# A change to a kernel

A Trainium2 kernel in Tile. Each change is traced through the code before it is run; then its result is given, and at the end why.

## The inputs

From the reference program:

~~~python
D_MODEL = 1024
BATCH = 1
SEQ = 1024
DEPTH = 1
CTX_LEN = 256
GRID_W = 64
EPS = 1e-6
N_MOD = 6
A_WIDTH = D_MODEL
A_GROUPS = 8
A_GROUP_DIM = A_WIDTH // A_GROUPS
A_CHUNK = 128
B_HEADS = 4
B_DK = D_MODEL // 2 // B_HEADS
B_DV = D_MODEL // B_HEADS
B_QK_WIDTH = B_HEADS * B_DK
B_V_WIDTH = B_HEADS * B_DV
GATE_RANK = 16
GATE_TEMP = 16.0
GLA_CHUNK = 64
D_FF = ((8 * D_MODEL // 3 + 255) // 256) * 256
IN_SIZES = (A_WIDTH, A_WIDTH, B_QK_WIDTH, B_QK_WIDTH, B_V_WIDTH, B_V_WIDTH,
            GATE_RANK, GATE_RANK, D_MODEL, D_MODEL)
kernel_name = "hybrid_gmlp_gla_diffusion_block"
_first_inputs = setup_inputs
_narrow_inputs = setup_inputs
~~~

The reference program's inputs, by name, type and shape:

~~~text
x: float32 [1, 1024, 1024]
c: float32 [1, 1024]
ctx: float32 [1, 256, 1024]
c_ctx: float32 [1024]
w_ada: float32 [1, 1024, 6144]
b_ada: float32 [1, 6144]
norm1_g: float32 [1, 1024]
w_in: float32 [1, 1024, 7200]
ln_v_g: float32 [1, 1024]
ln_v_b: float32 [1, 1024]
w_spatial: float32 [1, 8, 128, 128]
b_spatial: float32 [1, 8, 128]
w_alpha_f: float32 [1, 16, 512]
b_alpha_f: float32 [1, 512]
w_alpha_b: float32 [1, 16, 512]
b_alpha_b: float32 [1, 512]
gla_norm_g: float32 [1, 1024]
w_branch_a: float32 [1, 1024, 1024]
w_branch_b: float32 [1, 1024, 1024]
w_out: float32 [1, 1024, 1024]
norm2_g: float32 [1, 1024]
w_ffn_in: float32 [1, 1024, 5632]
w_ffn_out: float32 [1, 2816, 1024]
final_norm_g: float32 [1024]
~~~

## The kernel

This version passes the check below. Parts that the changes do not touch are left out, as marked.

~~~python
import itertools
from contextlib import ExitStack
import concourse.bass as bass
import concourse.tile as tile
from concourse import mybir
from concourse.masks import make_identity
from concourse._compat import with_exitstack
F32 = mybir.dt.float32
F32R = mybir.dt.float32r
U32 = mybir.dt.uint32
AF = mybir.ActivationFunctionType
ALU = mybir.AluOpType
AX = mybir.AxisListType
PSUM = bass.MemoryType.PSUM
P = 128
T = 1024
TC = 256
D = 1024
KT = D // P
NT = T // P
NTC = TC // P
HEADS = 4
DV = 256
EPS = 1e-6
C_U, C_V, C_Q, C_K, C_VV, C_R, C_AF, C_GA, C_GB = 0, 1024, 2048, 2560, 3072, 4096, 5120, 5152, 6176
DFF = 2816
NF = DFF // P
@with_exitstack
def block_kernel(
# ... lines 30 to 35 left out
    w_ada,
    b_ada,
    norm1_g,
    w_in,
# ... lines 40 to 56 left out
):
    nc = tc.nc
    x, ctx_in, out = x[0], ctx_in[0], out[0]
    w_ada, w_in, w_spatial = w_ada[0], w_in[0], w_spatial[0]
    w_branch_a, w_branch_b, w_out = w_branch_a[0], w_branch_b[0], w_out[0]
    w_ffn_in, w_ffn_out = w_ffn_in[0], w_ffn_out[0]
    cst = ctx.enter_context(tc.tile_pool(name="cst", bufs=1))
    slots = ctx.enter_context(tc.tile_pool(name="slots", bufs=40))
# ... lines 65 to 67 left out
    small = scope.enter_context(tc.tile_pool(name="small", bufs=2))
    def next_small(name):
        nonlocal small
        scope.close()
        small = scope.enter_context(tc.tile_pool(name=name, bufs=2, reuse_waits="tile"))
    dram = ctx.enter_context(tc.tile_pool(name="dram", bufs=1, space=bass.MemoryType.DRAM))
    psm = ctx.enter_context(tc.tile_pool(name="psm", bufs=4, space=PSUM))
    psg = ctx.enter_context(tc.tile_pool(name="psg", bufs=4, space=PSUM))
    uid = [0]
    def nm(s):
        uid[0] += 1
        return f"{s}_{uid[0]}"
    def slot(shape, dt=F32):
        return slots.tile(shape, dt, tag="s", name=nm("s"))
    def bank(shape=(P, 512)):
        return psm.tile(list(shape), F32, tag="m", name=nm("m"))
    def gbank(shape=(P, 512)):
        return psg.tile(list(shape), F32, tag="g", name=nm("g"))
    def f(ap):
        return ap.bitcast(F32)
    ident = cst.tile([P, P], F32, name="ident")
    make_identity(nc, ident)
    prow_c = cst.tile([16, P], F32, name="prow_c")
    nc.sync.dma_start(prow_c[0:8, :], c[0].rearrange("(k p) -> k p", p=P))
    nc.sync.dma_start(prow_c[8:16, :], c_ctx.rearrange("(k p) -> k p", p=P))
    prow = cst.tile([64, P], F32, name="prow")
    vecs = [(norm1_g[0], 8), (norm2_g[0], 8), (ln_v_g[0], 8), (ln_v_b[0], 8), (gla_norm_g[0], 8), (b_alpha_f[0], 4), (b_alpha_b[0], 4), (b_ada[0, 0:2048], 16)]
    r0 = 0
    for ap, n in vecs:
        nc.scalar.dma_start(prow[r0:r0 + n, :], ap.rearrange("(k p) -> k p", p=P))
        r0 += n
    ones = cst.tile([P, P], F32, name="ones")
    nc.vector.memset(ones, 1.0)
    nhalf = cst.tile([P, 8], F32, name="nhalf")
    nc.vector.memset(nhalf, -0.5)
    mtmp = slot([P, 2, P])
    mask_up = cst.tile([P, P], U32, name="mask_up")
    mask_lo = cst.tile([P, P], U32, name="mask_lo")
    nc.gpsimd.affine_select(out=mtmp[:, 0, :], in_=ones, pattern=[[1, P]], compare_op=ALU.is_ge, fill=0.0, base=0, channel_multiplier=-1)
    nc.gpsimd.affine_select(out=mtmp[:, 1, :], in_=ones, pattern=[[-1, P]], compare_op=ALU.is_ge, fill=0.0, base=0, channel_multiplier=1)
    nc.vector.tensor_copy(mask_up, mtmp[:, 0, :])
    nc.vector.tensor_copy(mask_lo, mtmp[:, 1, :])
    gab = slot([P, KT, 32])
    nc.gpsimd.dma_start(gab, w_in[:, C_AF:C_AF + 32].rearrange("(k p) f -> p k f", p=P))
    wg = slot([P, 512])
    nc.gpsimd.memset(wg, 0.0)
    for d, wa in enumerate((w_alpha_f[0], w_alpha_b[0])):
        for q in range(3):
            nc.gpsimd.dma_start(wg[64 * d + 16 * q:64 * d + 16 * q + 16, :], wa)
    wsc = slot([P, 2, 512], F32R)
    wgt, scanm = wsc[:, 0, :], wsc[:, 1, :]
    sm = slot([P, 512])
    nc.gpsimd.memset(sm, 1.0)
    nc.gpsimd.memset(sm.rearrange("p (c t) -> p c t", t=64)[:, :, 0:1], 0.0)
    nc.gpsimd.tensor_copy(scanm, sm)
    attzt = slot([P, 2, 512])
    nc.gpsimd.memset(attzt, 0.0)
    attz = [attzt[:, i, :] for i in range(2)]
    last_pe = [None]
    def pe(ins):
        if last_pe[0] is not None:
            tc.add_manual_dep(ins.ins, last_pe[0].name, mybir.DependencyInfo(mybir.DependencyClass.NoSync, mybir.DependencyReason.DATA), reason="pe")
        last_pe[0] = ins.ins
        return ins
    pinned = [True]
    def mm(ins):
        return pe(ins) if pinned[0] else ins
    ptp = gbank()
    mm(nc.tensor.transpose(ptp[:, :16], prow_c, ident[:16, :16]))
    cs = cst.tile([P, KT, 2], F32, name="cs")
    for i in range(2):
# ... lines 139 to 144 stand in the diff
    nc.vector.tensor_copy(pcol, ptp[:, :64])
    n1c, n2c, lngc, lnbc, glac = (pcol[:, 8 * i:8 * i + 8] for i in range(5))
    bac = (pcol[:, 40:44], pcol[:, 44:48])
    bsh, bsc = pcol[:, 48:56], pcol[:, 56:64]
    nc.vector.tensor_scalar(bsc, bsc, 1.0, None, op0=ALU.add)
    def rstd_of(ss, n, width):
        r = small.tile([P, 8], F32, tag="rstd", name=nm("rstd"), bufs=6)
# ... lines 152 to 165 stand in the diff
        pt = gbank()
        for i, k in enumerate(ks):
            for j, xt in enumerate(xn_tiles):
                mm(nc.tensor.transpose(pt[:, i * n + j * P:i * n + (j + 1) * P], xt[:, k * P:(k + 1) * P], ident))
        return modulate(pt, ks, n, dst, scale, shift, flip)
    def modulate(pt, ks, n, dst, scale, shift, flip):
        for i, k in enumerate(ks):
            src, hi_ap, lo_ap = pt[:, i * n:(i + 1) * n], dst(0, k), dst(1, k)
            raw = small.tile([P, 512], F32, tag="raw", name=nm("raw"), bufs=4)
            act = nc.scalar.activation(hi_ap, src, AF.Identity, bias=shift(k), scale=scale(k))
            dve = nc.vector.tensor_scalar(raw[:, :n], src, scale(k), shift(k), op0=ALU.mult, op1=ALU.add)
            (nc.gpsimd if flip(k) else nc.vector).tensor_sub(lo_ap, raw[:, :n], f(hi_ap))
        return act.ins, dve.ins
    class Fm:
        def __init__(self, halves=2):
            self.t = [[[] for _ in range(KT // 2)] for _ in range(2)]
            for _ in range(halves):
                self.more()
        def more(self):
            for part in range(2):
                for k in range(KT // 2):
                    self.t[part][k].append(slot([P, 2, 512], F32R))
        def get(self, part, k, t0, n):
            h, o = divmod(t0, 512)
            return self.t[part][k // 2][h][:, k % 2, o:o + n]
    hc = [[slot([P, 4, TC], F32R) for _ in range(2)] for _ in range(2)]
    def hc_get(part, k, t0, n):
        return hc[part][k // 4][:, k % 4, t0:t0 + n]
    def split_w(raw, shape, pool=None):
        if pool is None:
            hi = wspl.tile(shape, F32R, tag="w", name=nm("whi"))
            lo = wspl.tile(shape, F32R, tag="w", name=nm("wlo"))
        else:
            hi, lo = slot(shape, F32R), slot(shape, F32R)
        nc.scalar.copy(hi, raw)
        nc.vector.tensor_sub(lo, raw, f(hi))
        return hi, lo
    def raw_w(shape):
        return wraw.tile(shape, F32, tag="r", name=nm("wr"))
    first = [None]
    def load_in_order(dst, src):
        if first[0] is None:
            first[0] = nc.sync.dma_start(dst, src).ins
        else:
            with tc.issue_after(first[0]):
                first[0] = nc.sync.dma_start(dst, src).ins
    def load_w(dst, src):
        if pinned[0]:
            load_in_order(dst, src)
        else:
            with tc.issue_after(first[0]):
                nc.sync.dma_start(dst, src)
    def load_fm(w, c0):
        raw = raw_w([P, KT, P])
        load_w(raw, w[:, c0:c0 + P].rearrange("(k p) f -> p k f", p=P))
        return split_w(raw, [P, KT, P])
    PASS = ((0, 0), (0, 1), (1, 0))
    def mm_fm(ps, ws, get, t0, n, nk=KT):
        for k in range(nk):
            for i, (a, b) in enumerate(PASS):
                mm(nc.tensor.matmul(ps, ws[a][:, k, :], get(b, k, t0, n), start=k == 0 and i == 0, stop=k == nk - 1 and i == 2))
    def tm_unit(w, c0, get, nt, evac):
        banks = [bank((P, 2, 256)) for _ in range(nt // 2)]
        for kh in range(2):
            raw = raw_w([P, 4, 256])
            load_w(raw, w[kh * 512:(kh + 1) * 512, c0:c0 + 256].rearrange("(k p) f -> p k f", p=P))
            ws = split_w(raw, [P, 4, 256])
            for tp, ps in enumerate(banks):
                for j in range(2):
                    for k in range(4):
                        for i, (a, b) in enumerate(PASS):
                            mm(nc.tensor.matmul(
                                ps[:, j, :], get(b, 4 * kh + k, (2 * tp + j) * P, P), ws[a][:, k, :],
                                start=kh == 0 and j == 0 and k == 0 and i == 0, stop=kh == 1 and k == 3 and i == 2, skip_group_check=True,
                            ))
                if kh == 1:
                    evac(ps, tp)
    def fm_unit(w, c0, get, evac, halves=(0, 1), ws=None):
        ws = ws or load_fm(w, c0)
        for h in halves:
            ps = bank()
            mm_fm(ps, ws, get, h * 512, 512)
            evac(ps, h)
        return ws
    def rows_of(src, n):
        tiles = []
        for t in range(n):
            xt = slot([P, D])
# ... lines 254 to 296 stand in the diff
            sl = slice(64 * d + 32, 64 * d + 64)
            nc.vector.tensor_sub(dst[sl], ps[sl], f(dst[sl]))
    msk = small.tile([P, 2, 2], F32, tag="msk", name="msk", bufs=1)
    for d in range(2):
        nc.vector.tensor_reduce(msk[:, 0, d:d + 1], ident[:, 64 * d + 16:64 * d + 32], axis=AX.X, op=ALU.add)
    nc.vector.tensor_add(msk[:, 0, 0:1], msk[:, 0, 0:1], msk[:, 0, 1:2])
    nc.vector.tensor_scalar(msk[:, 1, 0:1], msk[:, 0, 0:1], -1.0, 1.0, op0=ALU.mult, op1=ALU.add)
    wgh = slot([P, 512], F32R)
    nc.scalar.copy(wgh, wg)
    nc.vector.tensor_sub(wg, wg, f(wgh))
    nc.vector.tensor_scalar(wgh, f(wgh), msk[:, 1, 0:1], None, op0=ALU.mult)
# ... lines 308 to 315 stand in the diff
                for j, xt in enumerate(xc):
# ... lines 317 to 376 stand in the diff
        mm_fm(ps, gws, hT.get, h * 512, 512)
        aft_evac(aft[:, h * 512:(h + 1) * 512], ps)
        if h == 0:
            lat_groups(4, 4)
    pinned[0] = False
    def log_gates(d, pieces):
        tmp, gt = slot([P, T]), slot([P, T])
        for h, rhs, o in pieces:
            n = rhs.shape[-1]
            ps = gbank()
            bcol = bac[d][:, h:h + 1]
            nc.tensor.matmul(ps[:, :n], wgt[64 * d:64 * d + 64, h * P:(h + 1) * P], rhs[64 * d:64 * d + 64], start=True, stop=True)
            nc.scalar.activation(tmp[:, o:o + n], ps[:, :n], AF.Abs, bias=bcol)
            nc.vector.tensor_scalar(gt[:, o:o + n], ps[:, :n], bcol, 0.0, op0=ALU.add, op1=ALU.min)
        nc.scalar.activation(tmp, tmp, AF.Exp, scale=-1.0)
        nc.scalar.activation(tmp, tmp, AF.Ln, bias=1.0)
        nc.vector.tensor_sub(gt, gt, tmp)
        e = tmp
        s = 1 if d == 0 else -1
        for o in (0, 512):
            nc.vector.tensor_tensor_scan(e[:, o:o + 512][:, ::s], f(scanm), gt[:, o:o + 512][:, ::s], 0.0, op0=ALU.mult, op1=ALU.add)
        lt = small.tile([P, T // 64], F32, tag="lt", name=nm("lt"), bufs=4)
        nc.vector.tensor_copy(lt, e.rearrange("p (c t) -> p c t", t=64)[:, :, 63 if d == 0 else 0])
        return e, gt, lt
    def gates(d, pieces):
        e, gt, lt = log_gates(d, pieces)
        e4 = e.rearrange("p (s c t) -> p s c t", c=2, t=64)[:, :, d, :]
        l2 = lt.rearrange("p (s c) -> p s c", c=2)[:, :, d]
        nc.vector.tensor_sub(e4, e4, l2.unsqueeze(2).to_broadcast([P, NT, 64]))
        nc.scalar.activation(gt, e, AF.Exp, scale=1.0 / 16)
        nc.scalar.activation(e, e, AF.Exp, scale=-1.0 / 16)
        return lt, gt, e
    def kv_products(kmat, sls, vs):
        ptr = gbank()
        kt = small.tile([P, 2, P], F32, tag="kt", name=nm("kt"), bufs=2)
        for j, sl in enumerate(sls):
            nc.tensor.transpose(ptr[:, j * P:(j + 1) * P], kmat[:, sl], ident)
        nc.scalar.copy(kt[:, :len(sls), :], ptr[:, :P * len(sls)])
        pkv = gbank((P, 2, DV))
        for j, vt in enumerate(vs):
            nc.tensor.matmul(pkv[:, j, :], kt[:, j, :], vt, start=j == 0, stop=True, skip_group_check=True)
        return pkv
    def seq(n):
        return slice(n * P, (n + 1) * P)
    def proj(name, n=8):
        return [dram.tile([P, T], F32, name=f"{name}{i}", tag=f"{name}{i}") for i in range(n)]
    bd = proj("bd")
    def head_gates(h):
        eqs, eks, dec = [], [], []
        for d in range(2):
            lt, eq, ek = gates(d, [(h, aft[:, o:o + 512], o) for o in (0, 512)])
            eqs.append(eq)
            eks.append(ek)
# ... lines 430 to 432 left out
            nc.scalar.activation(dc, dc, AF.Exp, scale=1.0 / 16)
            dec.append(dc)
        return eqs, eks, dec
    def head_products(h, eqs, eks):
        def times(es, scale):
            def evac(ps, hf):
                for e in es:
                    sl = e[:, hf * 512:(hf + 1) * 512]
                    nc.vector.scalar_tensor_tensor(sl, ps, scale, sl, op0=ALU.mult, op1=ALU.mult)
            return evac
        v = [slot([P, 4, DV]) for _ in range(2)]
        tm_unit(w_in, C_VV + h * DV, hT.get, NT, lambda ps, tp: nc.scalar.copy(v[tp // 2][:, 2 * (tp % 2):2 * (tp % 2) + 2, :], ps))
        fm_unit(w_in, C_K + h * P, hT.get, times(eks, 1.0))
        fm_unit(w_in, C_Q + h * P, hT.get, times(eqs, float(P) ** -0.5))
        return v
    def head(h, qq, kk, dec, v, between):
# ... lines 449 to 451 left out
        def in_order(emit):
            if last[0] is None:
                last[0] = emit().ins
            else:
                with tc.issue_after(last[0]):
                    last[0] = emit().ins
        store = [[slot([P, 4, DV]) for _ in range(2)] for _ in range(2)]
        def mst(d, n):
            return store[d][n // 4][:, n % 4, :]
        for d in range(2):
            n = (NT - 1) * d
            nc.vector.tensor_scalar(mst(d, n), sctx[h // 2][:, h % 2, d, :], dec[d][:, NT - 1:NT], None, op0=ALU.mult)
# ... lines 464 to 466 left out
        def keys_T(d, ns):
            ptr = gbank()
            kt = small.tile([P, 2, P], F32, tag="kt", name=nm("kt"), bufs=2)
            def emit():
                for j, n in enumerate(ns):
                    r = nc.tensor.transpose(ptr[:, j * P:(j + 1) * P], kk[d][:, seq(n)], ident)
                return r
            in_order(emit)
            nc.scalar.copy(kt[:, :len(ns), :], ptr[:, :P * len(ns)])
            return kt
        def advance(d, ns, kt):
            pkv = gbank((P, 2, DV))
            def emit():
                for j, n in enumerate(ns):
                    r = nc.tensor.matmul(pkv[:, j, :], kt[:, j, :], vt(n), start=j == 0, stop=True, skip_group_check=True)
                return r
            in_order(emit)
            for j, n in enumerate(ns):
                n2 = n + 1 - 2 * d
                t = small.tile([P, DV], F32, tag="nst", name=nm("nst"), bufs=3)
                nc.vector.tensor_add(t, pkv[:, j, :], mst(d, n))
                nc.vector.tensor_scalar(mst(d, n2), t, dec[d][:, min(n, n2):min(n, n2) + 1], None, op0=ALU.mult)
        kts = []
        for i in range(len(groups) + 1):
            if i < len(groups):
                kts.append(keys_T(*groups[i]))
# ... lines 493 to 495 left out
        rb = [slot([P, T]) for _ in range(2)]
        def scores(hf):
            for d, mask in ((0, mask_up), (1, mask_lo)):
                pa = gbank((P, 4, P))
                def emit():
                    for j in range(4):
                        sl = seq(4 * hf + j)
                        r = nc.tensor.matmul(pa[:, j, :], kk[d][:, sl], qq[d][:, sl], start=j == 0, stop=True, skip_group_check=True)
                    return r
                in_order(emit)
                nc.vector.copy_predicated(
                    out=attz[d].rearrange("p (s i) -> p s i", i=P), mask=mask.unsqueeze(1).to_broadcast([P, 4, P]), data=pa
                )
            att = small.tile([P, 4, P], F32, tag="raw", name=nm("att"), bufs=4)
            nc.vector.tensor_add(att.rearrange("p s i -> p (s i)"), attz[0], attz[1])
            return att
        def outputs(jp, att):
            po = gbank((P, 2, DV))
            def emit():
                for j in range(2):
                    n = 2 * jp + j
                    nc.tensor.matmul(po[:, j, :], qq[1][:, seq(n)], mst(1, n), start=j == 0, stop=False, skip_group_check=True)
                    nc.tensor.matmul(po[:, j, :], qq[0][:, seq(n)], mst(0, n), start=False, stop=False, skip_group_check=True)
                for j in range(2):
                    n = 2 * jp + j
                    r = nc.tensor.matmul(po[:, j, :], att[:, n % 4, :], vt(n), start=False, stop=True, skip_group_check=True)
                return r
            in_order(emit)
            on = small.tile([P, 2, DV], F32, tag="raw", name=nm("on"), bufs=4)
# ... lines 525 to 527 left out
            r = rstd_of(ss, 2, DV)
            for j in range(2):
                nc.scalar.activation(on[:, j, :], po[:, j, :], AF.Copy, scale=r[:, j:j + 1])
            return on
        def outputs_T(jp, on):
            pt = gbank((P, 2, DV))
            def emit():
                for fo in range(2):
                    for j in range(2):
                        r = nc.tensor.transpose(pt[:, fo, j * P:(j + 1) * P], on[:, j, fo * P:(fo + 1) * P], ident)
                return r
            in_order(emit)
            for fo in range(2):
                nc.vector.tensor_scalar(rb[fo][:, 2 * jp * P:2 * (jp + 1) * P], pt[:, fo, :], glac[:, 2 * h + fo:2 * h + fo + 1], None, op0=ALU.mult)
        atts = [scores(0), scores(1)]
        ons = []
        for jp in range(5):
            if jp < 4:
                ons.append(outputs(jp, atts[jp // 2]))
# ... lines 547 to 550 left out
    ev_bufs, banks = 7, (bank, gbank)
    def parts_of(raw, shape=(P, 2, 512)):
        hi, lo = slot(list(shape), F32R), slot(list(shape), F32R)
        nc.scalar.copy(hi, raw)
        nc.vector.tensor_sub(lo, raw, f(hi))
        return hi, lo
    def combined(op, xs, ys, eng):
        out = []
        for i, (a, b) in enumerate(zip(xs, ys)):
            o = slot([P, 2, 512])
            getattr(eng[i], op)(o, a, b)
            out.append(o)
# ... lines 563 to 565 left out
    def block_T(blk, xns, t, get_bank, scale, shift):
        for j in range(2):
            blk[j][t] = [slot([P, 2, 512]) for _ in range(2)]
        for k in range(KT):
            pt = get_bank()
            for i in range(4):
                pe(nc.tensor.transpose(pt[:, i * P:(i + 1) * P], xns[i][:, k * P:(k + 1) * P], ident))
            dst = blk[k // 4][t][(k % 4) // 2][:, k % 2, :]
            if k % 2:
                nc.vector.tensor_scalar(dst, pt, scale(k), shift(k), op0=ALU.mult, op1=ALU.add)
            else:
                nc.scalar.activation(dst, pt, AF.Identity, bias=shift(k), scale=scale(k))
    def first_operands(op, blk):
        op["B11"], op["B21"] = moving(blk[0][0]), moving(blk[1][0])
    def other_operands(op, blk, after):
# ... lines 581 to 586 left out
        after()
# ... lines 588 to 590 left out
    def weights(w, cols):
        got = []
        for c0 in cols:
            t = raw_w([P, KT, P])
            nc.sync.dma_start(t, w[:, c0:c0 + P].rearrange("(k p) f -> p k f", p=P))
            got.append(t)
        return got
    def weights_a(va):
        hi, lo = split_w(va, [P, KT, P])
        return {"A11": (hi[:, 0:4, :], lo[:, 0:4, :]), "A12": (hi[:, 4:8, :], lo[:, 4:8, :])}
    def weights_s(va, ga, ops, eng):
# ... lines 602 to 605 left out
        eng.tensor_add(s14[:, 0], s32[:, 1], a11)
        eng.tensor_sub(s14[:, 1], a12, s32[:, 1])
        for t, names in ((s32, ("S3", "S2")), (s14, ("S1", "S4"))):
            hi, lo = parts_of(t, (P, 2, 4, P))
            for i, name in enumerate(names):
                ops[name] = hi[:, i], lo[:, i]
        both = slot([P, 2, 4, P], F32R)
        nc.scalar.copy(both[:, 0], a22)
        nc.vector.tensor_sub(both[:, 1], a22, f(both[:, 0]))
        ops["A22"] = both[:, 0], both[:, 1]
    def product(ps, wts, mov, start):
        for k in range(4):
            for i, (a, b) in enumerate(PASS):
                pe(nc.tensor.matmul(ps, wts[a][:, k, :], mov[k // 2][b][:, k % 2, :], start=start and k == 0 and i == 0, stop=k == 3 and i == 2, skip_group_check=True))
    def tmp(s):
        return small.tile([P, 512], F32, tag="ev", name=nm(s), bufs=ev_bufs)
    def ahead_1(q, op, get_bank):
        q["A"] = get_bank()
        product(q["A"], q["ops"]["A11"], op["B11"], True)
        if q.get("p1") is None:
            q["p1"] = tmp("p1")
        nc.scalar.copy(q["p1"], q["A"])
    def ahead_2(q, op):
        product(q["A"], q["ops"]["A12"], op["B21"], False)
    def others(q, op, sink, mid=None):
# ... lines 631 to 633 left out
        nc.scalar.copy(q7, X)
# ... lines 635 to 649 left out
    def early_quads(op, todo, at, get_bank, p1s=None, between=None):
        pair = [{"ops": weights_a(*weights(todo[at + i][0], todo[at + i][1][:1])), "p1": p1s[i] if p1s else None} for i in range(2)]
# ... lines 652 to 658 left out
    def run_quads(op, todo, quads, hook=None):
        for fi, (w, cols, sink) in enumerate(todo):
# ... lines 661 to 670 left out
    def half(t):
        return slice((t - 1) * 512, t * 512)
    def four():
        t = [slot([P, 2, 512]) for _ in range(2)]
        return [t[i // 2][:, i % 2, :] for i in range(4)]
    def wide(w, c0, op, sink, hook):
        sums = [slot([P, 2, 512]) for _ in range(2)]
        def load(i, j, kp):
            t = raw_w([P, 2, 512])
# ... lines 680 to 682 left out
        def operand(name, kp):
# ... lines 684 to 700 left out
            return split_w(t, [P, 2, 512])
        def product4(banks, name, mov, start, side=()):
            side = list(side)
            for kp in range(2):
                wts = operand(name, kp)
                for tt in range(4):
                    for kk in range(2):
                        for i, (a, b) in enumerate(PASS):
                            pe(nc.tensor.matmul(banks[tt], op[mov][kp][b][:, kk, tt * P:(tt + 1) * P], wts[a][:, kk, :], start=start and kp == 0 and kk == 0 and i == 0, stop=kp == 1 and kk == 1 and i == 2, skip_group_check=True))
# ... lines 710 to 715 left out
        A, X = [gbank() for _ in range(4)], [bank() for _ in range(4)]
        product4(A, "A11", "B11", True)
        p1 = four()
        product4(X, "S3", "T3", True, each(lambda tt: nc.scalar.copy(p1[tt], A[tt])))
        q7 = four()
        product4(A, "A12", "B21", False, each(lambda tt: nc.scalar.copy(q7[tt], X[tt])))
        product4(X, "S2", "T2", False, each(lambda tt: sink(1, 1, tt, A[tt])))
        u3 = four()
        Y = [gbank() for _ in range(4)]
# ... lines 725 to 741 left out
    def h_raw(j, t):
        out = []
        for hi, lo in h_moving(j, t):
            o = slot([P, 2, 512])
            nc.vector.tensor_add(o, f(hi), f(lo))
            out.append(o)
        return out
    def in_place(op, dst, xs, ys):
        for d, a, b in zip(dst, xs, ys):
# ... lines 751 to 756 left out
    def h_others(op, b22, b12, after):
# ... lines 758 to 761 left out
        after()
# ... lines 763 to 767 left out
    vd = dram.tile([P, NT, D], F32, name="vd", tag="vd")
    def to_dram(dst, func):
        def sink(r, c, src):
            t = tmp("c11") if (r, c) == (1, 1) else src
            nc.scalar.activation(t, src, func)
            nc.sync.dma_start(dst[r - 1][:, half(c)], t)
# ... lines 774 to 782 left out
    todo = []
    for c0, dst, func in ((C_GB, gbd, AF.Sigmoid), (C_U, ud, AF.Gelu), (C_R, rd, None), (C_GA, gad, AF.Sigmoid)):
        for i in range(0, 8, 2):
            todo.append((w_in, (c0 + i * P, c0 + (i + 1) * P), to_dram(dst[i:i + 2], func) if func else times_b(i)))
    h_op = {"B11": h_moving(0, 0), "B21": h_moving(1, 0), "B22": h_moving(1, 1)}
    def ada_cols(chunk, dst):
        acc = slot([P, D])
        nc.vector.memset(acc, 0.0)
        nc.gpsimd.dma_start(acc[0:1, :], b_ada[0:1, chunk * D:(chunk + 1) * D])
        for k in range(KT):
            w = slot([P, D])
            nc.sync.dma_start(w, w_ada[k * P:(k + 1) * P, chunk * D:(chunk + 1) * D])
            nc.vector.scalar_tensor_tensor(acc, w, cs[:, k, 0:1], acc, op0=ALU.mult, op1=ALU.add)
            yield
        for hf in range(2):
            pb = gbank((P, 4, P))
            nc.tensor.matmul(pb, ones, acc[:, hf * 512:(hf + 1) * 512], start=True, stop=True)
            t = small.tile([P, 4, P], F32, tag="raw", name=nm("adat"), bufs=4)
            nc.vector.tensor_mul(t, pb, ident.unsqueeze(1).to_broadcast([P, 4, P]))
            nc.vector.tensor_reduce(dst[:, 4 * hf:4 * hf + 4], t, axis=AX.X, op=ALU.add)
    mods = [cst.tile([P, 8], F32, name=f"mod{i}") for i in range(4)]
    ada = (step for i in range(4) for step in ada_cols(2 + i, mods[i]))
    ahead = head_gates(0)
    sctx = [slot([P, 2, 2, DV]) for _ in range(2)]
    for d in range(2):
        ek, _, lt = log_gates(d, [(h, aftc, h * TC) for h in range(HEADS)])
# ... lines 809 to 813 left out
        nc.vector.tensor_sub(ek3, left.unsqueeze(2).to_broadcast([P, 2 * NT, 64]), ek3)
        nc.scalar.activation(ek, ek, AF.Exp, scale=1.0 / 16)
        nc.vector.tensor_mul(ek, ek, kc.rearrange("p h t -> p (h t)"))
        dc = small.tile([P, HEADS], F32, tag="dcc", name=nm("dcc"))
        nc.scalar.activation(dc, t2[:, :, d].rearrange("p (h n) -> p h n", n=NTC)[:, :, 1 - d], AF.Exp, scale=1.0 / 16)
        order = (0, 1) if d == 0 else (1, 0)
        for h in range(HEADS):
            pkv = kv_products(ek, [seq(2 * h + n) for n in order], [vc[n][:, h, :] for n in order])
            m = small.tile([P, DV], F32, tag="nst", name=nm("nst"), bufs=3)
            nc.vector.tensor_scalar(m, pkv[:, 0, :], dc[:, h:h + 1], None, op0=ALU.mult)
            nc.vector.tensor_add(sctx[h // 2][:, h % 2, d, :], m, pkv[:, 1, :])
    v = head_products(0, *ahead[:2])
    quads, sums, p1s = [], [], []
    for h in range(HEADS):
        now, ahead = ahead, None
        def between():
            if h + 1 < HEADS:
                global_next.append(head_gates(h + 1))
                return
            p1s.extend(four())
            for at in range(0, 4, 2):
                quads.extend(early_quads(h_op, todo, at, bank, p1s[at:at + 2]))
            sums.extend(h_first(h_op))
            global_next.append(None)
        global_next = []
        head(h, *now, v, between)
        ahead = global_next[0]
        if ahead:
            v = head_products(h + 1, *ahead[:2])
            [next(ada, None) for _ in range(11)]
    p1t = slot([P, 2, 512])
    quads.extend(early_quads(h_op, todo, 4, gbank, [p1t[:, i, :] for i in range(2)]))
    h_others(h_op, *sums, lambda: weights_s(*weights(*todo[0][:2]), quads[0]["ops"], nc.vector))
    def split_act(raw):
        hi, lo = slot([P, T], F32R), slot([P, T], F32R)
        nc.scalar.copy(hi, raw)
        nc.vector.tensor_sub(lo, raw, f(hi))
        return hi, lo
    def act_get(lst):
        return lambda part, k, t0, n: lst[k][part][:, t0:t0 + n]
    def row_of(col):
        row = slot([P, D])
        for hf in range(2):
            pb = gbank((P, 4, P))
            for j in range(4):
                k = 4 * hf + j
                nc.tensor.matmul(pb[:, j, :], col[:, k:k + 1].to_broadcast([P, P]), ident, start=j == 0, stop=True, skip_group_check=True)
            nc.vector.tensor_copy(row[:, hf * 512:(hf + 1) * 512], pb.rearrange("p j i -> p (j i)"))
        return row
    next_small("small_h")
    run_quads(h_op, todo, quads)
    KH = NF // 2
    lh, rh = slice(0, 512), slice(512, 1024)
    wsum = [{n: dram.tile([P, 512], F32, name=f"ws{n}{k}", tag=f"ws{n}{k}") for n in ("T1", "T2", "T3", "T4")} for k in range(KH)]
    def weight_sums():
        for k in range(KH):
            top, low = slot([P, D]), slot([P, D])
# ... lines 871 to 879 left out
            yield
    wsums = weight_sums()
    stats = cst.tile([P, NT, 2, 6], F32, name="bst")
# ... lines 883 to 888 left out
    wide(w_in, C_V, h_op, v_sink, lambda p: p in ("S3", "A12", "S2", "S1") and next(wsums, None))
    next_small("small_g")
    def row512(name):
        return small.tile([P, 512], F32, tag="raw", name=nm(name), bufs=7)
    bs = []
    for fo in range(KT):
        t = slot([P, T])
        nc.sync.dma_start(t, rd[fo])
        bs.append(split_act(t))
# ... lines 898 to 900 left out
    for hf in range(2):
        pt = gbank((P, 4, P))
        for j in range(4):
            nc.tensor.transpose(pt[:, j, :], wsp[:, 4 * hf + j, :], ident)
        nc.scalar.copy(wspT[:, 4 * hf:4 * hf + 4, :], pt)
    bsp = slot([P, 8, P])
    nc.gpsimd.dma_start(bsp.rearrange("p g q -> p (g q)"), b_spatial[0].rearrange("g q -> (g q)").partition_broadcast(P))
    for hf in range(2):
        pb = gbank((P, 4, P))
        nc.tensor.matmul(pb, ones, wspT[:, 4 * hf:4 * hf + 4, :], start=True, stop=True)
        for j in range(4):
            g = 4 * hf + j
            nc.vector.scalar_tensor_tensor(bsp[:, g, :], pb[:, j, :], lnbc[:, g:g + 1], bsp[:, g, :], op0=ALU.mult, op1=ALU.add)
# ... lines 914 to 918 left out
    nc.vector.scalar_tensor_tensor(shift, mv[:, :, 0], -1.0, rv, op0=ALU.mult, op1=ALU.mult)
    nxt = load_fm(w_branch_b, 0)
    ybd, as_, vg = proj("ybd"), [], None
    def mix(g):
        nonlocal vg
        if g % 2 == 0:
            vg = [slot([P, 4, 256]) for _ in range(2)]
            for hf in range(2):
                nc.sync.dma_start(vg[hf], vd[:, 4 * hf:4 * hf + 4, g * P:(g + 2) * P])
            for tt in range(NT):
                t = vg[tt // 4][:, tt % 4, :]
                if tt % 2:
                    nc.scalar.activation(t, t, AF.Identity, bias=shift[:, tt:tt + 1], scale=rv[:, tt:tt + 1])
                else:
                    nc.vector.tensor_scalar(t, t, mv[:, tt, 0:1], rv[:, tt:tt + 1], op0=ALU.subtract, op1=ALU.mult)
        u = slot([P, T])
        nc.sync.dma_start(u, ud[g])
        for hf in range(2):
            sl = slice(hf * 512, (hf + 1) * 512)
            pm = gbank((P, 4, P))
            for j in range(4):
                nc.tensor.matmul(pm[:, j, :], vg[hf][:, j, (g % 2) * P:(g % 2) * P + P], wspT[:, g, :], start=j == 0, stop=True, skip_group_check=True)
            mx = row512("mx").rearrange("p (s i) -> p s i", i=P)
            nc.vector.scalar_tensor_tensor(mx, pm, lngc[:, g:g + 1], bsp[:, g, :].unsqueeze(1).to_broadcast([P, 4, P]), op0=ALU.mult, op1=ALU.add)
            nc.vector.tensor_mul(u[:, sl], u[:, sl], mx.rearrange("p s i -> p (s i)"))
        as_.append(split_act(u))
    for fo in range(KT):
        def evac(ps, hf):
            sl = slice(hf * 512, (hf + 1) * 512)
            t = row512("sgb")
            nc.sync.dma_start(t, gbd[fo][:, sl])
            nc.vector.tensor_mul(t, ps, t)
            nc.sync.dma_start(ybd[fo][:, sl], t)
        ws, nxt = nxt, load_fm(*((w_branch_b, (fo + 1) * P) if fo + 1 < KT else (w_branch_a, 0)))
        fm_unit(w_branch_b, fo * P, act_get(bs), evac, ws=ws)
        mix(fo)
    def out_weights(n):
        cols = slice(n * 512, (n + 1) * 512)
        parts = []
        for kp in range(KT // 2):
            raw = raw_w([P, 2, 512])
            nc.sync.dma_start(raw, w_out[kp * 256:(kp + 1) * 256, cols].rearrange("(k p) f -> p k f", p=P))
            parts.append(split_w(raw, [P, 2, 512], pool=True))
        return parts
    yF = Fm()
    for fo in range(KT):
        def evac(ps, hf):
            sl = slice(hf * 512, (hf + 1) * 512)
            t, yb = row512("sga"), row512("yb")
            nc.sync.dma_start(t, gad[fo][:, sl])
            nc.sync.dma_start(yb, ybd[fo][:, sl])
            nc.vector.tensor_mul(t, ps, t)
            nc.vector.tensor_add(t, t, yb)
            hi, lo = (yF.get(part, fo, hf * 512, 512) for part in range(2))
            nc.scalar.copy(hi, t)
            nc.vector.tensor_sub(lo, t, f(hi))
        ws, nxt = nxt, load_fm(w_branch_a, (fo + 1) * P) if fo + 1 < KT else None
        fm_unit(w_branch_a, fo * P, act_get(as_), evac, ws=ws)
        next(wsums, None)
        if fo + 2 == KT:
            wo = out_weights(0)
    for _ in wsums:
        pass
# ... lines 982 to 985 left out
    x2d = [dram.tile([P, D], F32, name=f"x2d{tt}", tag=f"x2d{tt}") for tt in range(NT)]
    x2, xns = [], []
    def project(n, tt, wo):
        cols = slice(n * 512, (n + 1) * 512)
        if n == 0:
            xt = slot([P, D])
            nc.sync.dma_start(xt, x[tt * P:(tt + 1) * P, :])
            x2.append(xt)
        xt = x2[tt]
        ps = bank()
        for k in range(KT):
            for i, (a, b) in enumerate(PASS):
                pe(nc.tensor.matmul(ps, yF.get(b, k, tt * P, P), wo[k // 2][a][:, k % 2, :], start=k == 0 and i == 0, stop=k == KT - 1 and i == 2))
        t = row512("g1p")
        nc.vector.tensor_mul(t, ps, g1r[:, cols])
        nc.vector.tensor_add(xt[:, cols], xt[:, cols], t)
        if n == 1:
            xn = slot([P, D])
            rms_scaled(xt, xn)
            xns.append(xn)
            nc.sync.dma_start(x2d[tt], xt)
# ... lines 1007 to 1013 left out
    block_T(f_blk, xns[:4], 0, gbank, f_scale, f_shift)
# ... lines 1015 to 1018 left out
    ev_bufs, banks = 6, (gbank, bank)
    actd = [dram.tile([P, T], F32, name=f"actd{fi}", tag=f"actd{fi}") for fi in range(NF)]
    sk = [slot([P, 2, 512]) for _ in range(KH // 2 + 1)]
# ... lines 1022 to 1026 left out
    def raw_tile(*srcs):
        nraw[0] += 1
        t = raw_w([P, 2, 512]) if nraw[0] % 2 else wspl.tile([P, 2, 512], F32, tag="w", name=nm("wr2"))
        for i, src in enumerate(srcs):
            nc.sync.dma_start(t[:, i, :], src)
        return t
    def operands(name, k):
# ... lines 1034 to 1039 left out
        if name == "P7":
# ... lines 1041 to 1043 left out
            nc.scalar.copy(s, t[:, 0, :])
        elif name == "P6":
            t = raw_tile(act_q(k2, 1), wsum[k]["T2"])
            nc.vector.tensor_sub(t[:, 0, :], t[:, 0, :], s)
            nc.scalar.copy(s, t[:, 0, :])
# ... lines 1049 to 1057 left out
    def prepared(name):
        t = operands(name, 0)
        for k in range(KH):
            t, now = operands(name, k + 1) if k + 1 < KH else None, t
            yield parts_of(now)
    gen, early = prepared("P1"), []
    def act_sink(fi):
        keep = {}
        def sink(r, c, src):
# ... lines 1067 to 1069 left out
            if (3 - r, c) in keep:
                dst = keep[2, 1] if c == 1 else keep[1, 2]
                nc.vector.tensor_mul(dst, keep[1, c], keep[2, c])
                nc.sync.dma_start(actd[fi][:, half(c)], dst)
        return sink
    def f_hook(fi):
        nonlocal g2r
        if fi == NF - 1:
            g2r = row_of(g2)
            early.append(next(gen))
    g2r = None
    todo = [(w_ffn_in, (fi * P, DFF + fi * P), act_sink(fi)) for fi in range(NF)]
    quads = early_quads(f_op, todo, 0, gbank, None, lambda: block_T(f_blk, xns[4:], 1, bank, f_scale, f_shift))
    quads += early_quads(f_op, todo, 2, gbank)
    other_operands(f_op, f_blk, lambda: weights_s(*weights(*todo[0][:2]), quads[0]["ops"], nc.vector))
    run_quads(f_op, todo, quads, f_hook)
    def quarter(gen, banks, start, side=(), per=2):
        side = list(side)
        for k, o in enumerate(gen):
# ... lines 1089 to 1097 left out
    def residual(tt):
        xt = slot([P, D])
# ... lines 1100 to 1105 left out
    def finish(tt):
        xt = fin[tt]
# ... lines 1108 to 1172 left out
def kernel(**inputs):
# ... lines 1174 to 1180 left out
    for name in _INS:
        a = _np.ascontiguousarray(inputs[name])
        arrays[f"in_{name}_dram"] = a
        args.append(nc.dram_tensor(f"in_{name}_dram", a.shape, _mybir.dt.from_np(a.dtype), kind="ExternalInput").ap())
    for i, (shape, dtype) in enumerate(_OUTS):
        dt = _mybir.dt.from_np(_np.dtype(dtype))
        args.append(nc.dram_tensor(f"out_{i}_dram", shape, dt, kind="ExternalOutput").ap())
# ... lines 1188 to 1192 left out
~~~

## The check

Each version is built for the chip and then run in the instruction-level simulator with its race detector on. The run must end, and the outputs must be finite and agree with the reference within bounds. A version can fail by a data race, a semaphore race, a deadlock, NaN or inf, wrong values, a read of memory that it has not written, or a refusal by the build. The simulator fills memory that was never written with NaN and refuses most reads of bytes that still belong to an earlier tile. Tile gives a tile its slot at its first write; tiles of one tag take their slots in the order in which the code first writes them, while other ready work may be reordered; a deadlock over slots is found when the kernel is built.

## Change 1, to the kernel above

~~~diff
--- before.py
+++ after.py
@@ -139,6 +139,9 @@
         act_silu = nc.scalar.activation(cs[:, :, i], ptp[:, 8 * i:8 * i + 8], AF.Silu)
     with tc.issue_after(act_silu.ins):
         nc.scalar.preload_act_table_set("natural_log_exp_and_others")
+    cs4 = cst.tile([P, KT, 4], F32R, name="cs4")
+    nc.vector.tensor_copy(cs4[:, :, 0:2], cs)
+    nc.vector.tensor_sub(cs4[:, :, 2:4], cs, f(cs4[:, :, 0:2]))
     pcol = cst.tile([P, 64], F32, name="pcol")
     ptp = gbank()
     mm(nc.tensor.transpose(ptp[:, :64], prow, ident[:64, :64]))
@@ -152,14 +155,16 @@
         nc.vector.tensor_scalar(r[:, :n], ss, 1.0 / width, EPS, op0=ALU.mult, op1=ALU.add)
         nc.gpsimd.tensor_tensor(r[:, :n], r[:, :n], nhalf[:, :n], op=ALU.pow)
         return r
-    scaled = [None]
-    def rms_scaled(xt, dst=None):
+    def rms_scaled(xt, dst=None, eng=None):
         if dst is None:
             dst = slot([P, D])
         ss = small.tile([P, 1], F32, tag="ss", name=nm("ss"), bufs=4)
         nc.scalar.activation(dst, xt, AF.Square, accum_out=ss)
         r = rstd_of(ss, 1, D)
-        scaled[0] = nc.vector.tensor_scalar(dst, xt, r[:, 0:1], None, op0=ALU.mult).ins
+        if eng is nc.scalar:
+            nc.scalar.activation(dst, xt, AF.Copy, scale=r[:, 0:1])
+        else:
+            nc.vector.tensor_scalar(dst, xt, r[:, 0:1], None, op0=ALU.mult)
         return dst
     def modulate_T(xn_tiles, ks, dst, scale, shift, flip):
         n = P * len(xn_tiles)
@@ -254,43 +259,42 @@
             load_in_order(xt, src[t * P:(t + 1) * P, :])
             tiles.append(xt)
         return tiles
-    ada_w = {}
-    def load_ada(hf):
+    def ada_rows(n2):
         for k in range(KT):
-            w = slot([P, 2, 512])
-            load_in_order(w, w_ada[k * P:(k + 1) * P, 0:2048].rearrange("p (c f) -> p c f", c=2)[:, :, hf * 512:(hf + 1) * 512])
-            ada_w[hf, k] = w
+            w = slot([P, 1024])
+            load_in_order(w, w_ada[k * P:(k + 1) * P, n2 * 1024:(n2 + 1) * 1024])
+            ws = split_w(w, [P, 1024], pool=True)
+            for h in range(2):
+                for a in range(2):
+                    mm(nc.tensor.matmul(pada[2 * n2 + h], cs4[:, k, :], ws[a][:, h * 512:(h + 1) * 512], start=k == 0 and a == 0, stop=k == KT - 1 and a == 1))
+            yield
     def raw_ctx(c0):
         raw = slot([P, KT, P])
         load_in_order(raw, w_in[:, c0:c0 + P].rearrange("(k p) f -> p k f", p=P))
         return raw
     sh1 = cst.tile([P, 8, 2], F32, name="sh1")
     s1 = cst.tile([P, 8, 2], F32, name="s1")
-    pm = [bank((P, 2, 4, 2)) for _ in range(2)]
-    def ada_step(hf, k):
-        for ch in range(2):
+    pada = [bank((4, 512)) for _ in range(4)]
+    def columns(n2, dst, bias):
+        pc = gbank((P, 8, 4))
+        row = [slot([4, 512]) for _ in range(2)]
+        for h in range(2):
+            (nc.vector.tensor_copy if h else nc.scalar.copy)(row[h], pada[2 * n2 + h])
             for j in range(4):
-                mm(nc.tensor.matmul(pm[hf][:, ch, j, :], ada_w[hf, k][:, ch, j * P:(j + 1) * P], cs[:, k, :], start=k == 0 and ch == 0 and j == 0, stop=k == KT - 1, skip_group_check=True))
-    def columns(hf):
-        ks = slice(4 * hf, 4 * hf + 4)
-        def both(col):
-            return col[:, ks].unsqueeze(2).to_broadcast([P, 4, 2])
-        nc.vector.tensor_add(s1[:, ks, :], pm[hf][:, 1], both(bsc))
-        nc.vector.tensor_mul(s1[:, ks, :], s1[:, ks, :], both(n1c))
-        nc.vector.tensor_add(sh1[:, ks, :], pm[hf][:, 0], both(bsh))
+                mm(nc.tensor.transpose(pc[:, 4 * h + j, :], row[h][:, j * P:(j + 1) * P], ident[:4, :4]))
+        nc.vector.tensor_add(dst, pc[:, :, 2:4], bias.unsqueeze(2).to_broadcast([P, 8, 2]))
+        return nc.vector.tensor_add(dst, pc[:, :, 0:2], dst).ins
     xc, xl = rows_of(ctx_in, NTC), []
-    load_ada(0)
-    kraw = [raw_ctx(C_K + h * P) for h in range(2)]
-    load_ada(1)
-    kraw += [raw_ctx(C_K + h * P) for h in range(2, HEADS)]
-    xc = [rms_scaled(t) for t in xc]
+    xc = [rms_scaled(t, None, nc.scalar) for t in xc]
     graw = raw_w([P, KT, P])
     nc.vector.memset(graw, 0.0)
-    with tc.issue_after(scaled[0]):
+    for _ in range(1):
         for d in range(2):
             for q in range(3):
-                nc.vector.tensor_copy(graw[:, :, 64 * d + 16 * q:64 * d + 16 * q + 16], gab[:, :, 16 * d:16 * d + 16])
-        gws = split_w(graw, [P, KT, P], pool=True)
+                nc.gpsimd.tensor_copy(graw[:, :, 64 * d + 16 * q:64 * d + 16 * q + 16], gab[:, :, 16 * d:16 * d + 16])
+        gws = [slot([P, KT, P], F32R) for _ in range(2)]
+        nc.gpsimd.tensor_copy(gws[0], graw)
+        nc.gpsimd.tensor_sub(gws[1], graw, f(gws[0]))
     def aft_evac(dst, ps):
         nc.scalar.copy(dst, ps)
         for d in range(2):
@@ -308,8 +312,12 @@
     nc.vector.scalar_tensor_tensor(wgt, wg, msk[:, 0, 0:1], f(wgh), op0=ALU.mult, op1=ALU.add)
     ctx_mod = (lambda part, k: hc_get(part, k, 0, TC), lambda k: s1[:, k, 1:2], lambda k: sh1[:, k, 1:2], lambda k: k % 2 == 1)
     pts = []
-    for k in range(KT):
-        ada_step(0, k)
+    steps = ada_rows(0)
+    for _ in steps:
+        pass
+    for k, _ in enumerate(ada_rows(1)):
+        if k == 3:
+            columns(0, sh1, bsh)
         if k >= 4:
             pt = gbank()
             for i in range(2):
@@ -317,60 +325,63 @@
                     kk = 2 * (k - 4) + i
                     mm(nc.tensor.transpose(pt[:, i * TC + j * P:i * TC + (j + 1) * P], xt[:, kk * P:(kk + 1) * P], ident))
             pts.append(pt)
-    def ctx_half(hf):
-        columns(hf)
-        for i in range(2 * hf, 2 * hf + 2):
-            done = modulate(pts[i], (2 * i, 2 * i + 1), TC, *ctx_mod)
-        return done
-    kbanks = [bank((P, 2, TC)) for _ in range(2)]
+    columns(1, s1, bsc)
+    nc.vector.tensor_mul(s1, s1, n1c.unsqueeze(2).to_broadcast([P, 8, 2]))
+    def split_k(h):
+        with tc.issue_after(done[0]), tc.issue_after(done[1]):
+            return split_w(raw_ctx(C_K + h * P), [P, KT, P])
+    def ctx_products(*todo):
+        for k in range(KT):
+            for ps, ws in todo:
+                for i, (a, b) in enumerate(PASS):
+                    mm(nc.tensor.matmul(ps, ws[a][:, k, :], hc_get(b, k, 0, TC), start=k == 0 and i == 0, stop=k == KT - 1 and i == 2))
+    for i in range(2):
+        done = modulate(pts[i], (2 * i, 2 * i + 1), TC, *ctx_mod)
+    kws = split_k(0)
+    for i in range(2, 4):
+        done = modulate(pts[i], (2 * i, 2 * i + 1), TC, *ctx_mod)
     kc = slot([P, HEADS, TC])
-    def ctx_product(ps, ws, hf, start=True):
-        for k in range(4 * hf, 4 * hf + 4):
-            for i, (a, b) in enumerate(PASS):
-                mm(nc.tensor.matmul(ps, ws[a][:, k, :], hc_get(b, k, 0, TC), start=start and k == 0 and i == 0, stop=k == KT - 1 and i == 2, skip_group_check=True))
-    def split_k(h, after):
-        with tc.issue_after(after[0]), tc.issue_after(after[1]):
-            return split_w(kraw[h], [P, KT, P])
-    done = ctx_half(0)
-    ctx_product(kbanks[1][:, 0], gws, 0)
-    kws = [split_k(h, done) for h in range(2)]
-    ctx_product(kbanks[0][:, 0], kws[0], 0)
-    for k in range(2):
-        ada_step(1, k)
-    ctx_product(kbanks[0][:, 1], kws[1], 0, False)
-    for k in range(2, KT):
-        ada_step(1, k)
-    done = ctx_half(1)
-    for h in range(2):
-        ctx_product(kbanks[0][:, h], kws[h], 1)
-    nc.scalar.copy(kc[:, 0:2, :], kbanks[0])
-    ctx_product(kbanks[1][:, 0], gws, 1)
     aftc = slot([P, TC], F32R)
-    aft_evac(aftc, kbanks[1][:, 0])
-    kbank = bank((P, 2, TC))
-    for h in range(2, HEADS):
-        ws = split_k(h, done)
-        for hf in range(2):
-            ctx_product(kbank[:, h - 2], ws, hf, h == 2)
-    nc.scalar.copy(kc[:, 2:4, :], kbank)
+    pa, pk = bank(), bank()
+    ctx_products((pa[:, :TC], gws), (pk[:, :TC], kws))
+    aft_evac(aftc, pa[:, :TC])
+    nc.scalar.copy(kc[:, 0, :], pk[:, :TC])
+    for h in range(1, HEADS):
+        kws = split_k(h)
+        pk = bank()
+        ctx_products((pk[:, :TC], kws))
+        nc.scalar.copy(kc[:, h, :], pk[:, :TC])
     vc = [slot([P, HEADS, DV]) for _ in range(NTC)]
     hT = Fm()
     def lat_groups(t0, k0):
         for k in range(k0, k0 + 4):
             modulate_T(xl[t0:t0 + 4], (k,), lambda part, k: hT.get(part, k, t0 * P, 512), lambda k: s1[:, k, 0:1], lambda k: sh1[:, k, 0:1], lambda k: k % 2 == 1)
-    for h in range(HEADS):
-        def evac(ps, tp, h=h):
+    def value_weights(i):
+        raw = raw_w([P, 4, 256])
+        load_in_order(raw, w_in[(i % 2) * 512:(i % 2 + 1) * 512, C_VV + (i // 2) * DV:C_VV + (i // 2 + 1) * DV].rearrange("(k p) f -> p k f", p=P))
+        return split_w(raw, [P, 4, 256])
+    ahead = [value_weights(i) for i in range(2)]
+    for i in range(2 * HEADS):
+        if i % 2 == 0:
+            ps = bank((P, 2, 256))
+        ws = ahead.pop(0)
+        for j in range(2):
+            for k in range(4):
+                for n, (a, b) in enumerate(PASS):
+                    mm(nc.tensor.matmul(
+                        ps[:, j, :], hc_get(b, 4 * (i % 2) + k, j * P, P), ws[a][:, k, :],
+                        start=i % 2 == 0 and j == 0 and k == 0 and n == 0, stop=i % 2 == 1 and k == 3 and n == 2, skip_group_check=True,
+                    ))
+        if i % 2 == 1:
             for j in range(2):
-                nc.scalar.copy(vc[j][:, h, :], ps[:, j, :])
-        tm_unit(w_in, C_VV + h * DV, hc_get, NTC, evac)
-        if h < 2:
-            t0 = 4 * h
-            for t in range(t0, t0 + 4):
-                xt = slot([P, D])
-                load_in_order(xt, x[t * P:(t + 1) * P, :])
-                xl.append(rms_scaled(xt))
-        if h >= 1:
-            lat_groups(*((0, 0), (0, 4), (4, 0))[h - 1])
+                nc.scalar.copy(vc[j][:, i // 2, :], ps[:, j, :])
+        xt = slot([P, D])
+        load_in_order(xt, x[i * P:(i + 1) * P, :])
+        xl.append(rms_scaled(xt))
+        if i + 2 < 2 * HEADS:
+            ahead.append(value_weights(i + 2))
+        if i in (4, 6, 7):
+            lat_groups(*{4: (0, 0), 6: (0, 4), 7: (4, 0)}[i])
     aft = slot([P, T], F32R)
     for h in range(2):
         ps = bank()
~~~

### Trace

1. The diff in order.
 - `cs4` [P,8,4] F32R: hi of `cs` in columns 0:2, lo in 2:4.
 - `rms_scaled` gains `eng`; the last scaling may be a ScalarE `AF.Copy`.
 - `load_ada`/`ada_step` give way to `ada_rows(n2)`: three "s" slots per k, matmuls into `pada[2*n2+h]`, a yield.
 - `pm` (two "m" banks) becomes `pada` (four "m" banks).
 - `columns(n2, dst, bias)` now takes one "g" bank `pc`, two "s" slots, and eight transposes.
 - `graw`, `gws` filled by GpSimd.
 - `ada_rows(0)` runs whole, then `ada_rows(1)` with `columns(0, ...)` at k == 3 and the `pts` transposes at k >= 4; then `columns(1, s1, bsc)`.
 - `ctx_half`, `ctx_product`, `kbanks`, `kraw` are replaced by `split_k(h)` and `ctx_products`.
 - Values use `value_weights` two ahead; `xt` is loaded once per i; `lat_groups` runs at i = 4, 6, 7.

2. `cs4`. Who writes it before the first read? `tensor_copy(cs4[:, :, 0:2], cs)` and `tensor_sub(cs4[:, :, 2:4], ...)` cover all four columns, after both Silu activations filled `cs`. The matmul `cs4[:, k, :]` [128,4] by `ws[a][:, h*512:...]` [128,512] gives [4,512], one 2 KiB bank, both operands F32R. Legal and written.

3. Arithmetic of `ada_rows`. For k=0, a=0 each bank gets `start`; k=7, a=1 gets `stop`. Each group has a bank of its own, so interleaving h=0 and h=1 clears nothing of the other: the Trainium skill's PSUM page limits the clearing to the output's bank and quadrants. Rows 0,1 hold cs_hi·w, rows 2,3 hold cs_lo·w. `columns` adds `pc[:, :, 2:4]` plus bias, then `pc[:, :, 0:2]`. The sum is the full product for both condition columns; chunk 0 goes to `sh1` with `bsh`, chunk 1 to `s1` with `bsc`, then times `n1c`. Values come out right if the code runs.

4. The "m" banks: `psm` has bufs=4 and `pada` takes four. The next "m" tiles are `pa, pk = bank(), bank()`, first written after both `columns`, whose copies to `row[h]` release `pada`. `pada[0]` and `pada[1]` are released at k == 3 by `columns(0, ...)`. No cycle among "m" tiles by themselves.

5. The "g" banks: `psg` has bufs=4, one PSUM bank each. Trips of the second loop:
 - k=0..2: only `pada` matmuls. The two `ptp` tiles were read by Silu and by `tensor_copy(pcol, ...)`, so are free.
 - k=3: `columns(0, sh1, bsh)` takes `pc`, first "g" bank; the two `tensor_add` into `sh1` are its last readers, and they need `pc`, `pcol` and `sh1` only. It frees.
 - k=4: `pt = gbank()`, transposes of kk 0,1, `pts[0]`. Held: 1.
 - k=5, 6, 7: kk 2..7, `pts[1]`, `pts[2]`, `pts[3]`. Held: 4 of 4.
 - After the loop: `columns(1, s1, bsc)` calls `pc = gbank((P, 8, 4))`, a fifth "g" tile, first written by `nc.tensor.transpose(pc[:, 4 * h + j, :], ...)`.

6. Can any `pts` bank be given back before that transpose? Their only readers are the two instructions on `src` in `modulate(pts[i], ...)`: `activation(hi_ap, src, ..., bias=shift(k), scale=scale(k))` and `tensor_scalar(raw, src, scale(k), shift(k))`. `ctx_mod` makes `scale(k)` equal `s1[:, k, 1:2]`. `s1` is written by the two `tensor_add` of `columns(1, ...)`, which read `pc`, and by the `tensor_mul` with `n1c`. So: `pc` needs a bank, a bank needs `modulate`, `modulate` needs `s1`, `s1` needs `pc`. The cycle is closed.

7. Could reordering break it, with `pc` written before a `pts` tile? Tiles of one tag get slots at first write, in the order the code writes them, and `pts[0..3]` come first. Besides, every transpose here goes through `mm`, and `pinned[0]` is True until `pinned[0] = False`, so `pe` chains each PE instruction behind the previous one. `pc`'s transposes are also behind `product` steps k=4..7 and need `row[h]` from `pada[2..3]`, which stop only at k=7. No order escapes.

8. Did the removed code take such a bank? Its `columns` read `pm[hf]` directly, two "m" banks, and no "g" tile stood between `pts` and `modulate`. The four `pts` then filled `psg` harmlessly. The new transposes are what adds a fifth.

9. Is there a trace-time refusal ahead of this? `ctx_products((pk[:, :TC], kws))` passes one pair, and `for ps, ws in todo` unpacks it. `nc.gpsimd` touches `graw`, `gab`, `gws`, all SBUF. `ident[:4, :4]` matches a [4,128] input. Each `tensor_add` has one PSUM input. `AF.Copy` with a [P,1] scale is an ordinary pointer operand. Nothing printed is refused.

10. Remaining places, briefly. Slots of tag "s" at i=7: `wsc`, `attzt`, `gws` 2, `hc` 4, `kc`, `aftc`, `vc` 2 is 12; `hT` 12; `xl` at most 8, plus a few raw tiles: under 40. The bufs of `wraw` and `wspl` are left out, so whether two `value_weights` ahead fit cannot be settled. `split_k`'s `issue_after` orders ScalarE and VectorE after `done`, which does not wait for `split_k`'s work, so that closes no cycle.

11. Weighing. The numbers are right and the new operands are legal, but the fifth "g" tile waits for a bank whose only readers wait for that same tile. It holds on every schedule and is met when slots are assigned during the build, before any simulation. The forecast is a deadlock over the `psg` slots at `columns(1, s1, bsc)`.

Verdict before the run: it deadlocks (chance of passing: 4 in 100).

### Result

The version deadlocked.

~~~text
DeadlockException: Deadlock detected!
Tile g_84_382 (needed by I-386, InstMatmult from kernel.py::284) is waiting for a slot of tag 'g' of pool 'psg' (bufs=4); all of that tag's slots are held by g_71_332, g_75_347, g_79_362, g_83_377.
If the tiles on a line above must be live at the same time, raise bufs= for their tag or give some of them another tag.
  line 1199, in kernel: with _tile.TileContext(nc) as tc:
~~~

## Trying a fix

Steps 5 and 6 found it: `g_84_382` is `pc` of `columns(1, s1, bsc)`, and `g_71_332`, `g_75_347`, `g_79_362`, `g_83_377` are `pts[0]` to `pts[3]`. The repair must give `pc` a bank whose release does not depend on `s1`; tag "m" offers one.

~~~diff
--- before.py
+++ after.py
@@ -277,5 +277,5 @@
     pada = [bank((4, 512)) for _ in range(4)]
     def columns(n2, dst, bias):
-        pc = gbank((P, 8, 4))
+        pc = bank((P, 8, 4))
         row = [slot([4, 512]) for _ in range(2)]
         for h in range(2):
~~~

At k == 3 all four "m" banks hold `pada`, but the copy into `row[0]` is the last reader of `pada[0]`, and the first transpose into `pc` follows that copy, so a bank is free. The second `pc` finds the bank of `pada[1]` or of the first `pc`. The four `pts` keep "g" to themselves. The remaining risk is a later fault that the deadlock hid, in the value loop or the slots; none shows in the printed lines. Chance of passing: 83 in 100.

The patched version passed the check.

The run confirms that the cycle is gone and that no second fault stops this version in the check; the patched version was not run on a chip. The patch cures the fault for the check and keeps all of change 1. The first `pc` already had to follow the copy into `row[0]`, so the one line adds no order there.

## Why change 1 failed

The rule comes from the code and the message: tiles of one tag share `bufs` slots, and each live tile holds one until its last use. A tile on which those uses depend therefore needs a slot that the waiting tiles do not hold.

The earlier passing kernel also filled four `pts`, but its `columns` read `pm[hf]` directly, so no further "g" tile stood between them and `modulate`.

On a chip. The build stops while the instructions are being ordered, so no program exists and nothing reaches a chip.

The trace in hindsight. The verdict before the run was right. Steps 5 and 6 decided it, and both hold.

Step 7 has one false name: "behind `product` steps k=4..7". Those are the `pada` matmuls of `ada_rows(1)`; `product` is a later function. The ordering claim stands.

Step 10 left open the `wraw` and `wspl` counts, whose lines are left out. The patched version keeps `value_weights` two ahead and passes, so they fit there. Its slot sum recounts: 12 fixed, 12 of `hT` written by i = 7, at most 8 `xl`, 32 in all before raw tiles.

To carry over. When a change adds a tile to a tag whose slots may be filled by tiles waiting for a value, check whether that value is computed through the added tile. If so, count the live tiles at its first write against `bufs`.
